# Adaptive-norm transformer blocks with attention, Fourier mixing, expert routing and convolution

A Trainium2 kernel in Tile, and a series of changes to it. Each change is traced through the code, then its result is given.

The kernel runs 256 tokens of width 1024 through an adaptive-norm block with latent attention, Fourier mixing and 32 routed experts, then through blocks with joint attention, a convolution and feed-forward layers. Projections go through `proj`, which loads weight blocks, splits the weights into high and low F32R parts, takes activations already split the same way, and accumulates three TensorE products per 128-row slice and token tile in PSUM; VectorE and ScalarE evacuate the results. Modulation rows are computed by the generators `section_pe` and `section`, queued in `Background` and advanced by `tick` between weight blocks. Buffers are tagged tiles from pools with a fixed number of slots, and the framework derives every semaphore wait and slot release from the recorded accesses. Before any of this a short prologue loads the conditioning vectors, constants from `K_misc` and the small vectors and computes the first modulation `ab1` directly.

## The inputs

The reference program's inputs, by name, type and shape:

~~~text
x: float32 [1, 256, 1024]
c: float32 [1, 1024]
positions: int32 [1, 256]
w_ada: float32 [1, 1024, 6144]
b_ada: float32 [1, 6144]
g_norm_mix: float32 [1, 1024]
w_in: float32 [1, 1024, 3104]
g_q_lat: float32 [1, 256]
g_kv_lat: float32 [1, 256]
w_uq: float32 [1, 256, 8, 96]
w_uk: float32 [1, 256, 8, 64]
w_uv: float32 [1, 256, 8, 64]
w_branch_attn: float32 [1, 512, 1024]
w_branch_fourier: float32 [1, 512, 1024]
b_gates: float32 [1, 2048]
w_out: float32 [1, 1024, 1024]
g_norm_ffn: float32 [1, 1024]
w_router_group: float32 [1, 1024, 4]
b_router_group: float32 [1, 4]
w_router_expert: float32 [1, 1024, 4, 8]
b_router_expert: float32 [1, 4, 8]
w_expert_gate: float32 [1, 32, 1024, 256]
w_expert_up: float32 [1, 32, 1024, 256]
w_expert_down: float32 [1, 32, 256, 1024]
w_ada_final: float32 [1024, 2048]
b_ada_final: float32 [2048]
g_norm_final: float32 [1024]
c_2: float32 [1, 1024]
ctx_2: float32 [1, 256, 1024]
c_ctx_2: float32 [1024]
mod_w_2: float32 [2, 1024, 9216]
mod_b_2: float32 [2, 9216]
norm_g_2: float32 [2, 3, 1024]
ffn_w_gate_2: float32 [2, 2, 1024, 2816]
ffn_w_up_2: float32 [2, 2, 1024, 2816]
ffn_w_down_2: float32 [2, 2, 2816, 1024]
attn_w_in_2: float32 [1, 1024, 3072]
attn_w_out_2: float32 [1, 1024, 1024]
na_rpb_2: float32 [1, 8, 15, 31]
diff_lambda_2: float32 [1, 4, 64]
diff_subln_g_2: float32 [1, 128]
conv_w_in_2: float32 [1, 1024, 3072]
conv_w_out_2: float32 [1, 1024, 1024]
conv_w_2: float32 [1, 3, 1024]
final_g_2: float32 [1024]
~~~

## The kernel

This version passes the check below. Parts that the changes do not touch are left out, as marked.

~~~python
import math
from contextlib import ExitStack, nullcontext
import numpy as np
import concourse.bass as bass
import concourse.tile as tile
from concourse import mybir
F32 = mybir.dt.float32
F32R = mybir.dt.float32r
I32 = mybir.dt.int32
ALU = mybir.AluOpType
AF = mybir.ActivationFunctionType
AX = mybir.AxisListType
D = 1024
T = 256
KD = 8
NE = 32
CAP = 64
DFF = 2816
EPS = 1e-6
THETA = 10000.0
def shape_constants():
    f = np.float32
    c = {}
    ident = np.eye(128)
    tri = (np.arange(128)[:, None] < np.arange(128)[None, :])
    d = np.arange(64)
    ang = 2 * np.pi * np.outer(d, d) / 64
    cd = np.zeros((128, 256))
    for g in range(2):
        s = slice(64 * g, 64 * g + 64)
        cd[s, 64 * g:64 * g + 64] = np.cos(ang) / 8
        cd[s, 128 + 64 * g:192 + 64 * g] = -np.sin(ang) / 8
    inv1 = (np.float32(THETA) ** (-np.arange(0, 32, 2, dtype=np.float32) / np.float32(32))).astype(f)
    rows = np.concatenate([inv1, np.arange(32, 0, -1), np.arange(4, 0, -1), 64.0 * np.arange(32), np.arange(32),
                           256.0 * np.arange(8)])
    slot = 128.0 * np.arange(16)[None, :] + np.arange(128)[:, None]
    qc = np.arange(64)
    start = np.clip(qc - 8, 0, 48)
    out = ~((qc[None, :] >= start[:, None]) & (qc[None, :] < start[:, None] + 16))
    sel = np.zeros((128, 2, 2))
    for h in range(2):
        for r in range(2):
            sel[64 * h + r, h, r] = sel[64 * h + 32 + r, h, r] = 1
    c["K_misc"] = np.concatenate(
        [ident, tri, cd, np.broadcast_to(rows, (128, rows.size)), sel.reshape(128, 4), slot], axis=1).astype(f)
    s = np.arange(256)
    ang = 2 * np.pi * (np.outer(s, s) % 256) / 256
    c["K_cs"] = (np.concatenate([np.cos(ang), np.sin(ang)], axis=1) / 16).astype(f)
    c["K_iota"] = np.broadcast_to(np.arange(256), (128, 256)).astype(f).copy()
    c["K_colout"] = np.concatenate([out[::-1], out[::-1]], axis=0).astype(np.int32)
    c["K_flip"] = np.kron(np.eye(2), np.eye(64)[::-1]).astype(f)
    t = np.arange(256)
    inv2 = (np.float32(THETA) ** (-np.arange(16, dtype=np.float32) / np.float32(16))).astype(f)
    a2 = np.concatenate([(t // 64).astype(f)[:, None] * inv2, (t % 64).astype(f)[:, None] * inv2], axis=1)
    c["K_rope2"] = np.stack([np.cos(a2.astype(np.float64)), np.sin(a2.astype(np.float64))], axis=1).astype(f)
    return c
NROW = 16 + 32 + 4 + 32 + 32 + 8
class Pool:
    def __init__(self, p, bufs):
        self.p, self.bufs = p, bufs
    def tile(self, shape, dt, tag=None, name=None, bufs=1):
        tag = tag or name
        return self.p.tile(list(shape), dt, tag=tag, name=name or tag, bufs=self.bufs.get(tag, bufs))
class Turns:
    def __init__(self, *pools):
        self.n = {}
        self.use(*pools)
    def use(self, *pools):
        self.pools = [(p[0], p[2:]) for p in pools for _ in range(p[1])]
    def tile(self, shape, dt, tag):
        i = self.n.get(tag, 0)
        self.n[tag] = i + 1
        p, own = self.pools[i % len(self.pools)]
        return p.tile(shape, dt, tag=own[0] if own else tag)
class Joined:
    def __init__(self, *parts):
        self.parts = parts
    def __getitem__(self, idx):
        a, c = idx
        j = c.start // 256
        return self.parts[j][a, slice(c.start - 256 * j, c.stop - 256 * j)]
class Background:
    def __init__(self):
        self.q, self.done, self.frac, self.hold = [], set(), 0.0, 0
        self.ctx = nullcontext
    def add(self, name, gen):
        self.q.append((name, gen))
    def step(self, n=1.0):
        if self.hold:
            self.hold -= 1
            return
        self.frac += n
        while self.frac >= 1 and self.q:
            self.frac -= 1
            self.one()
        self.frac = min(self.frac, 1.0)
    def one(self):
        name, gen = self.q[0]
        try:
            with self.ctx():
                next(gen)
        except StopIteration:
            self.q.pop(0)
            self.done.add(name)
    def need(self, *names):
        while not all(n in self.done for n in names):
            self.one()
def body(tc, A, out, dbg=None, stop=None):
    nc = tc.nc
    V, S, P, PE = nc.vector, nc.scalar, nc.gpsimd, nc.tensor
    es = ExitStack()
    dbg = dbg or (lambda n, ap: None)
    def dbg2(n, xs_):
        for t in range(2):
            dbg(n + str(t), xs_[t])
    def pool(stack, name, bufs=None, **k):
        return Pool(stack.enter_context(tc.tile_pool(name=name, bufs=1, **k)), bufs or {})
# ... lines 118 to 126 left out
    e0 = es.enter_context(ExitStack())
    c0p = pool(e0, "c0")
    nmm = [0, 6]
    def pmm(shape=(128, 512), dt=F32):
        nmm[0] = (nmm[0] + 1) % nmm[1]
        return psp.tile(shape, dt, tag="mm" if nmm[0] < 4 else "fl")
    def pfl(shape=(128, 512), dt=F32):
        return psp.tile(shape, dt, tag="fl")
    def ptr(shape=(128, 512), dt=F32):
        return psp.tile(shape, dt, tag="tr")
    def half(h):
        return slice(512 * h, 512 * h + 512)
    def tok(t):
        return slice(128 * t, 128 * t + 128)
    cc = cst.tile([128, 3, 8], F32, name="cc")
    for i, n in enumerate(["c", "c_2", "c_ctx_2"]):
        src = A[n] if n == "c_ctx_2" else A[n][0]
        (P if i else nc.sync).dma_start(cc[:, i, :], src.rearrange("(p j) -> p j", j=8))
    cact = cst.tile([128, 3, 8], F32, name="cact")
    for i in range(3):
        S.activation(cact[:, i, :], cc[:, i, :], AF.Silu)
    cs1 = c0p.tile([128, 8, 32], F32, name="cs1")
    cs2 = c0p.tile([128, 8, 32], F32, name="cs2")
    for t_, cols in ((cs1, [0]), (cs2, [1, 2])):
        V.memset(t_, 0.0)
        for i, ci in enumerate(cols):
            V.tensor_copy(t_[:, :, i], cact[:, ci, :])
    ident = cst.tile([128, 128], F32, name="ident")
    S.dma_start(ident, A["K_misc"][:, 0:128])
    misc = c0p.tile([128, 384 + NROW + 4], F32, name="misc")
    S.dma_start(misc, A["K_misc"][:, 128:512 + NROW + 4])
    tri, cdm = misc[:, 0:128], misc[:, 128:384]
    o = 384
    def nextcols(n):
        nonlocal o
        o += n
        return misc[:, o - n:o]
    inv1, desc32, desc4, base64, iota32, off256 = (nextcols(n) for n in (16, 32, 4, 32, 32, 8))
    sel = nextcols(4).rearrange("p (h r) -> p h r", h=2)
    sel_r = cst.tile([128, 2, 2], F32R, name="sel_r")
    V.tensor_copy(sel_r, sel)
    iota = c0p.tile([128, 256], F32, name="iota")
    ones = c0p.tile([128, 128], F32, name="ones")
    V.memset(ones, 1.0)
    one_r = cst.tile([128, 1], F32R, name="one_r")
    V.tensor_copy(one_r, ones[:, 0:1])
    stag = c0p.tile([128, 128], F32, name="stag")
    where = {}
    small = []
    ncol = 0
    for names, ap in ((("b_sh1", "b_sc1"), A["b_ada"][0, 0:2048].rearrange("(k p) -> k p", p=128)),
                      (("g_mix",), A["g_norm_mix"][0].rearrange("(k p) -> k p", p=128)),
                      (("g_q",), A["g_q_lat"][0].rearrange("(k p) -> k p", p=128)),
                      (("g_kv",), A["g_kv_lat"][0].rearrange("(k p) -> k p", p=128)),
                      ([f"g2_{i}{j}" for i in range(2) for j in range(3)],
                       A["norm_g_2"].rearrange("i j (k p) -> (i j k) p", p=128)),
                      (("subln",), A["diff_subln_g_2"]),
                      ([f"conv{j}" for j in range(3)], A["conv_w_2"][0].rearrange("j (k p) -> (j k) p", p=128))):
        n = ap.shape[0]
        small.append((stag[ncol:ncol + n], ap))
        for i, name in enumerate(names):
            where[name] = (ncol + i * (n // len(names)), n // len(names))
        ncol += n
    colv = cst.tile([128, ncol], F32, name="colv")
    def gcol(name):
        c0, n = where[name]
        return colv[:, c0:c0 + n]
    bg, fl = Background(), Background()
    rows = {}
    def gemv_pe(w2d, c0, st):
        ps = pmm()
        wv = w2d.rearrange("(p j) n -> p j n", j=8)
        for j in range(8):
            raw = rawp.tile([128, 1024], F32, tag="raw")
            nc.sync.dma_start(raw, wv[:, j, c0:c0 + 1024])
            for h in range(2):
                g = 2 * h + j % 2
                PE.matmul(ps[32 * g:32 * g + 32, :], st[:, j, :], raw[:, half(h)], start=j < 2, stop=j > 5)
            if j % 2 and j < 7:
                yield None
        yield ps
    def section_pe(name, w2d, c0, b1d, cidx):
        n = len(cidx)
        row = drp.tile([n, 1024], F32, name=f"row_{name}")
        for i in range(n):
            rows[name, i] = row[i:i + 1]
        for pg in gemv_pe(w2d, c0, cs1 if n == 1 else cs2):
            yield
        cp = [sm.tile([128, 512], F32R, tag=tag) for tag in ("rhi", "rlo")]
        split(pg, *cp)
        br = sm.tile([2, 1024], F32, name="gvb")
        nc.sync.dma_start(br[0:n], b1d[c0:c0 + 1024].rearrange("(o n) -> o n", o=1).to_broadcast([n, 1024]))
        for h in range(2):
            ps = ptr((n, 512))
            for i, c_ in enumerate(cp):
                PE.matmul(ps, sel_r[:, h, 0:n], c_, start=i == 0, stop=i == 1)
            V.tensor_tensor(br[0:n, half(h)], br[0:n, half(h)], ps, op=ALU.add)
        P.dma_start(row, br[0:n])
    def gemv(w2d, c0, b1d, cidx, early):
        accs = []
        for _ in cidx:
            acc = accp.tile([128, 1024], F32, tag="acc")
# ... lines 229 to 232 left out
        for j in range(8):
            raw = (rawp if early else mrawp).tile([128, 1024], F32, tag="raw")
# ... lines 235 to 238 left out
    def section(name, w2d, c0, b1d, cidx, early=False):
        for accs in gemv(w2d, c0, b1d, cidx, early):
            yield
        for i, acc in enumerate(accs):
            row = drp.tile([1, 1024], F32, name=f"row_{name}{i}")
            rows[name, i] = row
            rs = sm.tile([2, 1024], F32, name="gvb")[0:1]
            for h in range(2):
                hi = sm.tile([128, 512], F32R, tag="rhi")
                lo = sm.tile([128, 512], F32R, tag="rlo")
# ... lines 249 to 255 left out
    def want(name, *a, pe=False, **k):
        bg.add(name, (section_pe if pe else section)(name, *a, **k))
    def bcrow(name, i=0):
        t = bcp.tile([128, 1024], F32, tag="bc")
        nc.sync.dma_start(t, rows[name, i].to_broadcast([128, 1024]))
        return t
    def ab(nsh, nsc, i, g, tag):
        st = sm.tile([16, 128], F32, name="abst", bufs=2)
        nc.sync.dma_start(st[0:8], rows[nsh, i].rearrange("o (k p) -> (o k) p", p=128))
        nc.sync.dma_start(st[8:16], rows[nsc, i].rearrange("o (k p) -> (o k) p", p=128))
        ps = ptr((128, 16))
        PE.transpose(ps, st, ident[:16, :16])
        r = sm.tile([128, 2, 8], F32, name=tag, bufs=2)
        V.scalar_tensor_tensor(r[:, 0, :], ps[:, 8:16], 1.0, g, op0=ALU.add, op1=ALU.mult)
        V.tensor_copy(r[:, 1, :], ps[:, 0:8])
        return r
    def rsqrt(v, n):
        z = sm.tile([128, n], F32, name=f"rs_z{n}", bufs=3)
        w = sm.tile([128, n], F32, name=f"rs_w{n}", bufs=3)
        vs = [v]
        for i in range(2):
            q = sm.tile([128, n], F32, name=f"rs_q{i}{n}", bufs=3)
# ... lines 278 to 290 left out
    def rms(xt, perm=False):
        xh = xhp.tile([128, 1024], F32, tag="xh")
        r = rms_r(xt, xh)
        if perm:
            V.tensor_scalar(xh.rearrange("t (j p) -> t j p", j=8), xt.rearrange("t (p j) -> t j p", j=8), r, -0.125, op0=ALU.mult, op1=ALU.mult)
        else:
            for h in range(2):
                V.tensor_scalar(xh[:, half(h)], xt[:, half(h)], r, -0.125, op0=ALU.mult, op1=ALU.mult)
        return xh
    def rms_r(xt, tmp):
        ss = sm.tile([128, 2], F32, name="ss", bufs=3)
        for h in range(2):
            S.activation(tmp[:, half(h)], xt[:, half(h)], AF.Square, scale=1.0 / 32, accum_out=ss[:, h:h + 1])
        v = sm.tile([128, 1], F32, name="rs_v", bufs=3)
        V.tensor_scalar(v, ss[:, 0:1], ss[:, 1:2], EPS, op0=ALU.add, op1=ALU.add)
        return rsqrt(v, 1)
    def tr4(src, k0, nk=4, alloc=ptr):
        ps = alloc((128, nk, 128))
        for k in range(nk):
            PE.transpose(ps[:, k, :], src[:, 128 * (k0 + k):128 * (k0 + k) + 128], ident)
        return ps
    def affine(i, dst, src, a, b):
        if i % 2:
            V.tensor_scalar(dst, src, a, b, op0=ALU.mult, op1=ALU.add)
        else:
            S.activation(dst, src, AF.Identity, scale=a, bias=b)
    def split(src, hi, lo):
        S.copy(hi, src)
        return V.tensor_tensor(lo, src, hi.bitcast(F32), op=ALU.subtract)
    def xpair(w, ntok, tag="xT"):
        return [(w.tile([128, 4, ntok], F32R, tag=tag + "h"), w.tile([128, 4, ntok], F32R, tag=tag + "l")) for _ in range(2)]
    def percol(pairs):
        return [(hi[:, k, :], lo[:, k, :]) for hi, lo in pairs for k in range(4)]
    def norm_T(w, xx, mod, alloc=ptr, wu=None):
        pairs = xpair(w, 256)
        for t in range(2):
            xh = rms(xx[t])
            for b in range(2):
                ps = tr4(xh, 4 * b, alloc=alloc)
                u = (wu or w).tile([128, 4, 128], F32, tag="u", bufs=2)
                for k in range(4):
                    affine(k, u[:, k, :], ps[:, k, :], mod[:, 0, 4 * b + k:4 * b + k + 1], mod[:, 1, 4 * b + k:4 * b + k + 1])
                last = split(u, pairs[b][0][:, :, tok(t)], pairs[b][1][:, :, tok(t)])
        bg.ctx = lambda: tc.issue_after(last.ins)
        return percol(pairs)
    def wrows(w2d, k0, nk, c0, n):
        return w2d[128 * k0:128 * (k0 + nk), c0:c0 + n].rearrange("(k p) n -> p k n", p=128)
    def wtile(w, w2d, k0, nk, c0, n, rawp=rawp):
# ... lines 339 to 341 left out
        for k in range(0, nk, step):
            m = min(step, nk - k)
            raw = rawp.tile([128, m, n * len(ws)], F32, tag="raw")
            for j, src in enumerate(ws):
                nc.sync.dma_start(raw[:, :, n * j:n * j + n], wrows(src, k0 + k, m, c0, n))
            hi = w.tile([128, m, n * len(ws)], F32R, tag="whi")
            lo = w.tile([128, m, n * len(ws)], F32R, tag="wlo")
# ... lines 349 to 351 left out
    def mm3(ps, xh, xl, wh, wl, start, stop):
        PE.matmul(ps, xh, wh, start=start, stop=False)
        PE.matmul(ps, xh, wl, start=False, stop=False)
        PE.matmul(ps, xl, wh, start=False, stop=stop)
    def tick(rate):
        bg.step(rate)
        fl.step(FLD)
    def proj(w, xT, w2d, c0, n, groups, rate=0.0, pre=None, blocks=None):
        blocks = blocks or list(range(0, len(xT), 4))
        last = blocks[-1] + 3
        res = {}
        ws = {}
        for g, tts in enumerate(groups):
            for t in tts:
                res[t] = pmm((128, n))
            for kb in blocks:
                if g == 0:
                    tick(rate)
                    ws[kb] = wtile(w, w2d, kb, 4, c0, n)
                for i in range(4):
                    for t in tts:
                        xh, xl = xT[kb + i]
                        mm3(res[t], xh[:, tok(t)], xl[:, tok(t)], *ws[kb][i], kb + i == blocks[0], kb + i == last and pre is None)
            if pre is not None:
                for t in tts:
                    pre(res[t])
        return res
    def resid(w, xt, cs_, ps, gate, s=None, tag="pr", bufs=2):
        tm = w.tile([128, 512], F32, tag=tag, bufs=bufs)
        if s is None:
            V.tensor_tensor(tm, ps, gate[:, cs_], op=ALU.mult)
        else:
            V.scalar_tensor_tensor(tm, ps, s, gate[:, cs_], op0=ALU.mult, op1=ALU.mult)
        V.tensor_tensor(xt[:, cs_], xt[:, cs_], tm, op=ALU.add)
    w_ada, b_ada, w_fin, b_fin = A["w_ada"][0], A["b_ada"][0], A["w_ada_final"], A["b_ada_final"]
    mw, mb = A["mod_w_2"], A["mod_b_2"]
    x = [xp.tile([128, 1024], F32, tag="x") for _ in range(2)]
    ab1 = cst.tile([128, 2, 8], F32, name="ab1")
    bm = sm.tile([128, 8], F32, name="bm")
    for s_ in (1, 0):
        for ps in gemv_pe(w_ada, 1024 * s_, cs1):
            pass
        cp = sm.tile([128, 512], F32, tag=("rlo", "rhi")[s_])
        S.copy(cp, ps)
        if s_:
            for t in range(2):
                nc.sync.dma_start(x[t], A["x"][0, tok(t), :])
            for dst, src in small:
                nc.sync.dma_start(dst, src)
            ps = ptr((128, ncol))
            PE.transpose(ps, stag[:ncol, :], ident[:ncol, :ncol])
            V.tensor_copy(colv, ps)
            V.scalar_tensor_tensor(bm, gcol("b_sc1"), 1.0, gcol("g_mix"), op0=ALU.add, op1=ALU.mult)
        ps = ptr((128, 8))
        for k in range(8):
            PE.matmul(ps[:, k:k + 1], cp[:, tok(k % 4)], sel[:, k // 4, 0:1], start=True, stop=True)
        if s_:
            V.tensor_tensor(ab1[:, 0, :], ps, gcol("g_mix"), op=ALU.mult)
            V.tensor_tensor(ab1[:, 0, :], ab1[:, 0, :], bm, op=ALU.add)
        else:
            V.tensor_tensor(ab1[:, 1, :], ps, gcol("b_sh1"), op=ALU.add)
    srcs = {"a": (w_ada, b_ada, [0]), "f": (w_fin, b_fin, [0]), "m": (mw[0], mb[0], [1, 2])}
    for n, src, s_, on_pe in FIRST:
        w_, b_, ci = srcs[src]
        want(n, w_, 1024 * s_, b_, ci, **{"pe" if on_pe else "early": True})
    for i in range(2):
        for s_ in range(0 if i else 3, 9):
            want(f"m{i}_{s_}", mw[i], 1024 * s_, mb[i], [1, 2] if i == 0 and s_ < 5 else [1])
    e1 = es.enter_context(ExitStack())
    w = pool(e1, "w1", dict(whi=4, wlo=4, xTh=2, xTl=2, zn=2, qk=2, pr=2, pT=3, acc=1))
    uT = norm_T(w, x, ab1, pmm)
    w_in = A["w_in"][0]
    R1 = BG1
    brow = w.tile([4, 512], F32, tag="pr")
    nc.sync.dma_start(brow, A["b_gates"].rearrange("o (g n) -> (o g) n", g=4))
    bh = w.tile([4, 512], F32R, name="bh")
    bl = w.tile([4, 512], F32R, name="bl")
    split(brow, bh, bl)
    sel4 = w.tile([4, 4], F32R, name="sel4")
    V.tensor_copy(sel4, ident[0:4, 0:4])
    pos_i = w.tile([128, 2], I32, name="pos_i")
    with nc.allow_non_contiguous_dma("256 positions"):
        nc.sync.dma_start(pos_i, A["positions"][0].rearrange("(t p) -> p t", p=128))
    pos = w.tile([128, 2], F32, name="pos")
    V.tensor_copy(pos, pos_i)
    ang = w.tile([128, 2, 16], F32, name="ang")
    for t in range(2):
        V.tensor_scalar(ang[:, t, :], inv1, pos[:, t:t + 1], None, op0=ALU.mult)
    trig = w.tile([128, 2, 2, 16], F32, name="trig")
# ... lines 441 to 448 left out
    MAGIC = 12582912.0
    for i, shift in enumerate([math.pi / 2, 0.0]):
        kk = w.tile([128, 2, 16], F32, name="kk")
        red = w.tile([128, 2, 16], F32, name="red", bufs=2)
# ... lines 453 to 464 left out
    def rope(dst, src, nh):
        cb = cos1.rearrange("p t (o f) -> p t o f", o=1).to_broadcast([128, 2, nh, 16])
        sb = sin1.rearrange("p t (o f) -> p t o f", o=1).to_broadcast([128, 2, nh, 16])
        x1, x2 = src[:, :, :, 0:16], src[:, :, :, 16:32]
        ta, tb, td = (w.tile([128, 2, nh, 16], F32, tag="pT") for _ in range(3))
        te = w.tile([128, 2, nh, 16], F32, tag="pr")
        V.tensor_tensor(ta, x1, cb, op=ALU.mult)
        V.tensor_tensor(tb, x2, sb, op=ALU.mult)
        V.tensor_tensor(td, x2, cb, op=ALU.mult)
        V.tensor_tensor(te, x1, sb, op=ALU.mult)
        V.tensor_tensor(dst[:, :, :, 0:16], ta, tb, op=ALU.subtract)
        V.tensor_tensor(dst[:, :, :, 16:32], td, te, op=ALU.add)
# ... lines 477 to 479 left out
    wq = w.tile([128, 2, 768], F32, tag="gates", bufs=2)
    nc.sync.dma_start(wq, A["w_uq"][0].rearrange("(k p) h d -> p k (h d)", p=128))
    wkv = w.tile([128, 2, 2, 512], F32, tag="gates", bufs=2)
# ... lines 483 to 485 left out
    ss = w.tile([128, 4], F32, name="ss4")
    zn = [w.tile([128, 512], F32, tag="zn") for t in range(2)]
# ... lines 488 to 497 left out
    znT = accp.tile([128, 4, 256], F32, tag="acc")
# ... lines 499 to 506 left out
    kr0 = w.tile([128, 2, 1, 32], F32, name="kr0")
    for t in range(2):
        V.tensor_copy(kr0[:, t, 0, :], pskr[t])
    kr = w.tile([128, 2, 1, 32], F32, name="kr")
    rope(kr, kr0, 1)
    qf = w.tile([128, 2, 8, 96], F32, name="qf")
    kf = w.tile([128, 2, 8, 96], F32, name="kf")
    vf = [w.tile([128, 512], F32, tag="zn") for t in range(2)]
# ... lines 515 to 531 left out
    fin = [xhp.tile([128, 512], F32, tag="xh") for _ in range(2)]
    for t in range(2):
        S.copy(fin[t], psf[t])
    cs = accp.tile([128, 2, 512], F32, tag="acc")
    nc.sync.dma_start(cs, A["K_cs"].rearrange("(t p) n -> p t n", p=128))
    fT = []
    def fourier(c):
        ps = pmm()
        for t in range(2):
            PE.matmul(ps, fin[t][:, 128 * c:128 * c + 128], cs[:, t, :], start=t == 0, stop=t == 1)
        f1 = w.tile([128, 512], F32, tag="f1")
        S.copy(f1, ps)
        ps2 = pmm((128, 256))
        PE.matmul(ps2, cdm[:, 0:128], f1[:, 0:256], start=True, stop=False)
        PE.matmul(ps2, cdm[:, 128:256], f1[:, 256:512], start=False, stop=True)
        pair = (w.tile([128, 256], F32R, tag="fTh", bufs=4), w.tile([128, 256], F32R, tag="fTl", bufs=4))
        split(ps2, *pair)
        fT.append(pair)
    gates = [w.tile([128, 2048], F32, tag="gates", bufs=2) for _ in range(2)]
    def gate_chunk(g):
        def pre(ps):
            PE.matmul(ps, sel4[:, g:g + 1].to_broadcast([4, 128]), bh, start=False, stop=False)
            PE.matmul(ps, sel4[:, g:g + 1].to_broadcast([4, 128]), bl, start=False, stop=True)
        pss = proj(w, uT, w_in, 1056 + 512 * g, 512, [[0, 1]], R1, pre)
        for t in range(2):
            S.copy(gates[t][:, 512 * g:512 * g + 512], pss[t])
    scale = 96.0 ** -0.5
    aT = []
    for hp in range(4):
        pTs = []
        for h in (2 * hp, 2 * hp + 1):
# ... lines 563 to 566 left out
            qk = w.tile([96, 2, 256], F32, tag="qk")
# ... lines 568 to 572 left out
            nm = w.tile([128, 2], F32, name="nm", bufs=2)
            sums = w.tile([128, 2], F32, name="sums", bufs=2)
            V.tensor_reduce(nm, ps, axis=AX.X, op=ALU.max)
            V.tensor_scalar(nm, nm, -scale, None, op0=ALU.mult)
            pr = w.tile([128, 2, 256], F32, tag="pr")
# ... lines 578 to 586 left out
            pT = w.tile([128, 2, 256], F32, tag="pT")
# ... lines 588 to 597 left out
        pair = (w.tile([128, 256], F32R, tag="aTh", bufs=4), w.tile([128, 256], F32R, tag="aTl", bufs=4))
# ... lines 599 to 607 left out
    rw = c0p.tile([128, 8, 36], F32, name="rw")
    nc.sync.dma_start(rw[:, :, 0:4], A["w_router_group"][0].rearrange("(p j) n -> p j n", j=8))
    nc.sync.dma_start(rw[:, :, 4:36], A["w_router_expert"][0].rearrange("(p j) g e -> p j (g e)", j=8))
    rb = c0p.tile([1, 36], F32, name="rb")
    nc.sync.dma_start(rb[:, 0:4], A["b_router_group"])
    nc.sync.dma_start(rb[:, 4:36], A["b_router_expert"].rearrange("o g e -> o (g e)"))
    bg.need("sh2", "sc2")
    A2 = c0p.tile([128, 8], F32, name="A2")
    B2 = c0p.tile([128, 8], F32, name="B2")
    g2 = c0p.tile([128, 8], F32, name="g2")
    nc.sync.dma_start(B2, rows["sh2", 0].rearrange("o (p j) -> (o p) j", j=8))
    nc.sync.dma_start(A2, rows["sc2", 0].rearrange("o (p j) -> (o p) j", j=8))
    nc.sync.dma_start(g2, A["g_norm_ffn"][0].rearrange("(p j) -> p j", j=8))
    V.scalar_tensor_tensor(A2, A2, 1.0, g2, op0=ALU.add, op1=ALU.mult)
    mrg = [w.tile([128, 1024], F32, tag="qk"[t] + "f") for t in range(2)]
    mT = xpair(w, 256)
    for h in range(2):
        pa = proj(w, aT, A["w_branch_attn"][0], 512 * h, 512, [[0, 1]], R1)
        pf = proj(w, fT, A["w_branch_fourier"][0], 512 * h, 512, [[0, 1]], R1)
        for t in range(2):
            tm = w.tile([128, 512], F32, tag="pr")
# ... lines 629 to 631 left out
            ps = tr4(mrg[t], 4 * h)
            split(ps, mT[h][0][:, :, tok(t)], mT[h][1][:, :, tok(t)])
    bg.need("gt1")
    gt1 = bcrow("gt1")
    mT = percol(mT)
    for h in range(2):
        po = proj(w, mT, A["w_out"][0], 512 * h, 512, [[0, 1]], R1)
        for t in range(2):
            resid(w, x[t], half(h), po[t], gt1)
    bg.need("m0_0", "m0_1")
    mdc = ab("m0_0", "m0_1", 1, gcol("g2_00"), "md1")
    e1.close()
    if stop == "h1":
# ... lines 645 to 652 left out
    xc = [xcp.tile([128, 1024], F32, tag="xc") for _ in range(2)]
    tT = [w.tile([128, 4, 256], F32, tag="raw") for _ in range(2)]
    tT_d = drp.tile([128, 8, 256], F32, name="tT_d")
    xq = [(w.tile([128, 1024], F32R, name=f"xqh{t}"), w.tile([128, 1024], F32R, name=f"xql{t}")) for t in range(2)]
    slotid = w.tile([128, 16], F32, name="slotid")
    nc.sync.dma_start(slotid, A["K_misc"][:, 512 + NROW + 4:])
    xhs = []
    for t in range(2):
        xh = rms(x[t], perm=True)
        for b in range(2):
            ps = tr4(xh, 4 * b)
            for k in range(4):
                j = 4 * b + k
                affine(k, tT[b][:, k, tok(t)], ps[:, k, :], A2[:, j:j + 1], B2[:, j:j + 1])
        xhs.append(xh)
    for t in range(2):
        nc.sync.dma_start(xc[t], A["ctx_2"][0, tok(t), :])
    def st(shape, name):
        return w.tile(shape, F32, name=name)
    def bro(ap2, n):
        return ap2.rearrange("p (t o) -> p t o", o=1).to_broadcast([128, 2, n])
    def rowc(ap, n):
        return ap.rearrange("p (o n) -> p o n", o=1).to_broadcast([128, 2, n])
    lg = ptr((128, 2, 36))
# ... lines 677 to 680 left out
    def first_max(v, n, desc, name, oh):
        mx = st([128, 2], name + "m")
        V.tensor_reduce(mx, v, axis=AX.X, op=ALU.max)
        V.tensor_tensor(oh, v, bro(mx, n), op=ALU.is_equal)
        V.tensor_tensor(oh, oh, rowc(desc, n), op=ALU.mult)
        mi = st([128, 2], name + "i")
        V.tensor_reduce(mi, oh, axis=AX.X, op=ALU.max)
        V.tensor_tensor(oh, oh, bro(mi, n), op=ALU.is_equal)
        return mx
    BIG = 1e30
# ... lines 691 to 697 left out
    O = st([128, 2, 2, 32], "O")
# ... lines 699 to 702 left out
    M = st([128, 2, 32], "M")
# ... lines 704 to 724 left out
    def router_rest():
        dia = w.tile([128, 4, 128], F32, tag="csg")
# ... lines 727 to 757 left out
    cmb_h = w.tile([128, 2, 32], F32R, name="cmb_h")
    cmb_l = w.tile([128, 2, 32], F32R, name="cmb_l")
    cnt_i = w.tile([128, 1], I32, name="cnt_i")
# ... lines 761 to 763 left out
    wg_, wu_, wd_ = A["w_expert_gate"][0], A["w_expert_up"][0], A["w_expert_down"][0]
    def onehot(dst, tmp, a0, a1, s1, s2):
        V.tensor_scalar(tmp, a0, s1, None, op0=ALU.is_equal)
        V.scalar_tensor_tensor(dst, a1, s2, tmp, op0=ALU.is_equal, op1=ALU.add)
    def load_gu(e_gate, e_up, b):
        raw = ering.tile([128, 2, 2, 256], F32, tag="raw")
        for i, src in enumerate((e_gate, e_up)):
            nc.sync.dma_start(raw[:, i], src.rearrange("(p j) n -> p j n", j=8)[:, 2 * b:2 * b + 2, :])
        return raw
    def load_dn(e_down, s_):
        raw = ering.tile([128, 1024], F32, tag="raw")
        nc.sync.dma_start(raw, e_down.rearrange("(p s) n -> p s n", s=2)[:, s_])
        return raw
    def hidden(pg, wcol, pre="", bufs=2):
        sg = w.tile([128, 256], F32, tag=pre + "sg", bufs=bufs)
        S.activation(sg, pg[:, 0:256], AF.Silu)
        hh = w.tile([128, 2, 128], F32, tag=pre + "hh", bufs=bufs)
        V.scalar_tensor_tensor(hh, pg[:, 256:512].rearrange("t (p s) -> t s p", s=2), wcol,
                               sg.rearrange("t (p s) -> t s p", s=2), op0=ALU.mult, op1=ALU.mult)
        return hh
    def hidden_T(hh, pre="", bufs=2):
        ps = ptr((128, 2, 128))
        for s_ in range(2):
            PE.transpose(ps[:, s_, :], hh[:, s_, :], ident)
        hT = w.tile([128, 2, 128], F32, tag=pre + "hT", bufs=bufs)
        V.tensor_copy(hT, ps)
        return hT
    def gather(g):
        for t in range(2):
            tmp = w.tile([128, 256], F32, tag="oh2")
            Sg = w.tile([128, 256], F32R, tag="Sg")
            onehot(Sg, tmp, iota, iota, ddg[:, t, g:g + 1], ddg[:, 2 + t, g:g + 1])
            Ss[g].append(Sg)
        for k2 in range(0, 8, 2):
            ps = pmm((128, 2, 256))
            for k in (k2, k2 + 1):
# ... lines 800 to 804 left out
                xg = w.tile([128, 256], F32, tag="XG")
                affine(k, xg, ps[:, k - k2, :], A2[:, k:k + 1], B2[:, k:k + 1])
                XGs[g].append(xg)
    def slot_weights(g):
        ps = ptr((128, 2, 2))
        for pl in range(2):
            p = 2 * g + pl
            n = 0
            for t in range(2):
                for c_ in (cmb_h, cmb_l):
                    PE.matmul(ps[:, pl, :], Ss[g][t][:, tok(pl)], c_[:, t, 2 * p:2 * p + 2], start=n == 0, stop=n == 3)
                    n += 1
        V.tensor_copy(wslot[0:64, 2 * g:2 * g + 2], ps[0:64, :, 0])
        V.tensor_copy(wslot[64:128, 2 * g:2 * g + 2], ps[64:128, :, 1])
    def overflow():
        most = nc.values_load(cnt_i[0:1, 0:1], min_val=0, max_val=T)
        with tc.If(most > CAP):
            for t in range(2):
                for h in range(2):
                    ox = w.tile([128, 512], F32, tag="o_w", bufs=2)
                    V.tensor_tensor(ox, xq[t][0][:, half(h)].bitcast(F32), xq[t][1][:, half(h)].bitcast(F32), op=ALU.add)
                    ps = tr4(ox, 0)
                    ot = w.tile([128, 4, 128], F32, tag="o_w", bufs=2)
# ... lines 828 to 830 left out
            ecur = w.tile([128, 1], F32, name="ecur")
            V.memset(ecur, -1.0)
            with tc.For_i(0, NE, 1) as e:
                V.tensor_scalar(ecur, ecur, 1.0, None, op0=ALU.add)
                pick = w.tile([128, 32], F32, name="o_pick")
                V.tensor_scalar(pick, iota32, ecur, None, op0=ALU.is_equal)
                we = w.tile([128, 2], F32, name="o_we")
                so = w.tile([128, 2, 32], F32, name="o_so")
# ... lines 839 to 843 left out
                for t in range(2):
                    pg = ptr()
                    for k in range(8):
                        ot = w.tile([128, 128], F32, name="o_t")
                        nc.sync.dma_start(ot, tT_d[:, k, tok(t)])
                        ow = w.tile([128, 2, 256], F32, tag="o_w", bufs=2)
# ... lines 850 to 853 left out
                    for h in range(2):
                        py = ptr()
                        for f in range(2):
                            ow = w.tile([128, 512], F32, tag="o_w", bufs=2)
# ... lines 858 to 860 left out
    hid = drp.tile([128, 22, 256], F32, name="hid")
    def ctx_up():
        wg, wu = A["ffn_w_gate_2"][0, 0], A["ffn_w_up_2"][0, 0]
        for fc in range(0, 22, 2):
            pss = []
            for src in (wg, wu):
# ... lines 867 to 875 left out
                if src is wg:
                    sg = w.tile([128, 2, 256], F32, tag="csg")
# ... lines 878 to 883 left out
    def expert_down(p):
        wdn = [[load_dn(wd_[e], s_) for e in (2 * p, 2 * p + 1)] for s_ in range(2)]
        hT = hidden_T(hhs[p])
        tmp = w.tile([128, 256], F32, tag="oh2")
        ST = w.tile([128, 256], F32R, tag="ST", bufs=2)
        onehot(ST, tmp, drow[:, 0, :], drow[:, 1, :], slotid[:, p:p + 1], slotid[:, p:p + 1])
        ys = []
        for h in range(2):
# ... lines 892 to 896 left out
            ys.append([w.tile([128, 512], F32R, tag=tag) for tag in ("yh", "yl")])
# ... lines 898 to 906 left out
    for g in range(8):
# ... lines 908 to 911 left out
        XG = XGs[g]
        for pl in range(2):
# ... lines 914 to 919 left out
            if p == 10:
                bg.need("scf", "shf")
                ering.use((rawp, RAW), (w, EW), (xhp, 2, "xh"))
                scb, shb = (accp.tile([128, 1024], F32, tag="acc") for _ in range(2))
                gfb = ering.tile([128, 1024], F32, tag="raw")
# ... lines 925 to 948 left out
    def final_norm():
        for t in range(2):
            xh = xhp.tile([128, 1024], F32, tag="xh")
            r = rms_r(x[t], xh)
            for h in range(2):
                V.scalar_tensor_tensor(xh[:, half(h)], x[t][:, half(h)], r, scb[:, half(h)], op0=ALU.mult, op1=ALU.mult)
                V.tensor_tensor(x[t][:, half(h)], xh[:, half(h)], shb[:, half(h)], op=ALU.add)
    def ctx_down():
        for h in range(2):
            ps = [pfl() for _ in range(2)]
            for f in range(0, 22, 2):
                hr = rawp.tile([128, 2, 256], F32, tag="raw")
                nc.sync.dma_start(hr, hid[:, f:f + 2, :])
                hi, lo = (w.tile([128, 2, 256], F32R, tag="csg") for _ in range(2))
# ... lines 963 to 972 left out
    def ffn(i, f, xT, gate, rate):
        wg, wu, wd = A["ffn_w_gate_2"][i, f], A["ffn_w_up_2"][i, f], A["ffn_w_down_2"][i, f]
        hT = []
        for fc in range(0, 22, 4):
            nf = min(4, 22 - fc)
            hs = [w.tile([128, 512], F32, tag="sg", bufs=3) for _ in range(2)]
# ... lines 979 to 996 left out
            for s2 in range(0, nf, 2):
# ... lines 998 to 1001 left out
                hi = w.tile([128, 2, 256], F32R, tag="hTh")
                lo = w.tile([128, 2, 256], F32R, tag="hTl")
# ... lines 1004 to 1033 left out
        def gate():
            bg.need(names[2])
            return bcrow(names[2])
# ... lines 1037 to 1068 left out
    lv = mrawp.tile([128, 4, 64], F32, tag="raw")
    nc.sync.dma_start(lv.rearrange("p a d -> p (a d)"), A["diff_lambda_2"].rearrange("o a d -> o (a d)").to_broadcast([128, 256]))
    lp = w.tile([128, 2, 64], F32, name="lp")
    V.tensor_tensor(lp, lv[:, 0:4:2, :], lv[:, 1:4:2, :], op=ALU.mult)
    ls = w.tile([128, 2], F32, name="ls")
    V.tensor_reduce(ls, lp, axis=AX.X, op=ALU.add)
    S.activation(ls, ls, AF.Exp)
    nlam = w.tile([128, 1], F32, name="nlam")
    V.tensor_tensor(nlam, ls[:, 1:2], ls[:, 0:1], op=ALU.subtract)
    V.tensor_scalar(nlam, nlam, -lam_init, None, op0=ALU.add)
    subg = w.tile([128, 1], F32, name="subg")
    V.tensor_scalar(subg, gcol("subln"), 1.0 - lam_init, None, op0=ALU.mult)
    rt = w.tile([128, 2, 2, 32], F32, name="rt2")
    nc.sync.dma_start(rt, A["K_rope2"].rearrange("(t p) i f -> p t i f", p=128))
    colout = w.tile([128, 64], I32, name="colout")
    nc.sync.dma_start(colout, A["K_colout"])
    flip = w.tile([128, 128], F32, name="flip")
    nc.sync.dma_start(flip, A["K_flip"])
    neg = w.tile([128, 64], F32, name="neg")
# ... lines 1088 to 1090 left out
    qT = {n: w.tile([128, 4, 256], F32, name=n) for n in ("qa", "qb")}
    kT = {n: w.tile([128, 4, 512], F32, name=n) for n in ("ka", "kb")}
    vv = {n: [w.tile([128, 512], F32, tag=n) for _ in range(4)] for n in ("va", "vb")}
    w_ai = A["attn_w_in_2"][0]
    def qkv(n, c0):
        pss = proj(wp, xT, w_ai, c0, 512, [[0, 1]] if n[0] == "q" else [[0, 1], [2, 3]], BG3)
        for t, ps in pss.items():
# ... lines 1098 to 1100 left out
            tk = xhp.tile([128, 512], F32, tag="xh")
            if n[1] == "b" and t < 2:
# ... lines 1103 to 1105 left out
                for dst, f1, f2, op in ((d1, cb, sb, ALU.subtract), (d2, sb, cb, ALU.add)):
                    ta = w.tile([128, 8, 32], F32, tag="pr")
                    tb = w.tile([128, 8, 32], F32, tag="pr")
# ... lines 1109 to 1118 left out
    ss8 = w.tile([128, 8], F32, name="ss8")
    dnb = bcp.tile([128, 2, 512], F32, tag="bc")
    dn = [dnb[:, t, :] for t in range(2)]
    for h in range(4):
        pT = xcp.tile([128, 4, 256], F32, tag="xc")
        for t in range(2):
            prs, rs = [], []
            for m in range(2):
# ... lines 1127 to 1129 left out
                nm = w.tile([128, 1], F32, name="nm", bufs=4)
                V.tensor_reduce(nm, ps, axis=AX.X, op=ALU.max)
                V.tensor_scalar(nm, nm, -0.125, None, op0=ALU.mult)
                pr = w.tile([128, 512], F32, tag="pr")
                su = w.tile([128, 1], F32, name="su", bufs=4)
# ... lines 1135 to 1155 left out
    for t in range(2):
# ... lines 1157 to 1159 left out
        u = ff.tile([128, 4, 128], F32, tag="u", bufs=2)
# ... lines 1161 to 1163 left out
    for hp in range(4):
        pTs = [xcp.tile([128, 4, 256], F32, tag="xc") for _ in range(2)]
        bias = []
        for i in range(2):
            h = 2 * hp + i
            bi = w.tile([128, 6, 64], F32, tag="bias", bufs=2)
            for u_ in range(2):
                src = bass.AP(tensor=rpb.tensor, offset=rpb.offset + h * 465 - 48 + (5 - u_) * 31, ap=[[1, 64], [31, 6], [1, 64]])
                nc.sync.dma_start(bi[64 * u_:64 * u_ + 64], src)
            V.tensor_scalar(bi, bi, 8.0, None, op0=ALU.mult)
            V.copy_predicated(bi, colout.rearrange("p (o n) -> p o n", o=1).to_broadcast([128, 6, 64]),
                              neg.rearrange("p (o n) -> p o n", o=1).to_broadcast([128, 6, 64]))
            bias.append(bi)
        for t in range(2):
            for i in range(2):
# ... lines 1179 to 1183 left out
                pr = w.tile([128, 512], F32, tag="pr")
                nm = w.tile([128, 1], F32, name="nm", bufs=4)
                V.tensor_reduce(nm, ps, axis=AX.X, op=ALU.max)
                V.tensor_scalar(nm, nm, -0.125, None, op0=ALU.mult)
                su = w.tile([128, 1], F32, name="su", bufs=4)
# ... lines 1189 to 1191 left out
                S.copy(pTs[i][:, :, tok(t)], tr4(pr, 0))
        po = pmm((128, 256))
        for c in range(4):
            for i in range(2):
                h = 2 * hp + i
                PE.matmul(po[64 * i:64 * i + 64, :], vv["va"][c][:, 64 * h:64 * h + 64], pTs[i][:, c, :], start=c == 0, stop=c == 3)
        split(po, mT[0][0][:, hp, :], mT[0][1][:, hp, :])
    mT = percol(mT)
    bg.need("m0_5")
    gt = bcrow("m0_5")
    for h in range(2):
        pss = proj(wp, mT, A["attn_w_out_2"][0], 512 * h, 512, [[0, 1]], BG3, blocks=[4, 0])
        for t in range(2):
            resid(w, x[t], half(h), pss[t], gt)
    e3.close()
    if stop == "attn":
        dbg2("x", x)
        return es.close()
    lat_ffn(0, 1, 6, "g2_02", BG4)
    lat_ffn(1, 0, 0, "g2_10", BG4)
    bg.need("m1_3", "m1_4")
    md = ab("m1_3", "m1_4", 0, gcol("g2_11"), "md0")
    bg.hold = 4
    w = pool(e3, "w5", dict(whi=4 - FFB, wlo=4 - FFB))
    wp = Turns((ff, FFB), (w, 4 - FFB))
    xT = norm_T(ff, x, md)
    w_ci = A["conv_w_in_2"][0]
    uT = w.tile([128, 8, 258], F32, name="uT")
    P.memset(uT[:, :, 0:1], 0.0)
    P.memset(uT[:, :, 257:258], 0.0)
    vT = w.tile([128, 8, 256], F32, name="vT")
    for h in range(2):
        uk = [w.tile([128, 512], F32, tag="uk", bufs=4) for t in range(2)]
        pc = proj(wp, xT, w_ci, 1024 + 512 * h, 512, [[0, 1]], 1.0)
        for t in range(2):
            S.copy(uk[t], pc[t])
        ph = proj(wp, xT, w_ci, 2048 + 512 * h, 512, [[0, 1]], 1.0)
        for t in range(2):
            V.tensor_tensor(uk[t], ph[t], uk[t], op=ALU.mult)
            S.copy(uT[:, 4 * h:4 * h + 4, 1 + 128 * t:129 + 128 * t], tr4(uk[t], 0))
        for k in range(4 * h, 4 * h + 4):
            for j in range(3):
                c0 = where[f"conv{j}"][0] + k
                cw = colv[:, c0:c0 + 1]
                if j == 0:
                    V.tensor_scalar(vT[:, k, :], uT[:, k, 0:256], cw, None, op0=ALU.mult)
                else:
                    V.scalar_tensor_tensor(vT[:, k, :], uT[:, k, j:j + 256], cw, vT[:, k, :], op0=ALU.mult, op1=ALU.add)
    mT2 = xpair(w, 256, "m")
    for h in range(2):
        pb = proj(wp, xT, w_ci, 512 * h, 512, [[0, 1]], 1.0)
        for t in range(2):
            bgt = w.tile([128, 512], F32, tag="uk", bufs=4)
            S.copy(bgt, pb[t])
            ps = tr4(bgt, 0)
            u = ff.tile([128, 4, 128], F32, tag="u", bufs=2)
            V.tensor_tensor(u, ps, vT[:, 4 * h:4 * h + 4, tok(t)], op=ALU.mult)
            split(u, mT2[h][0][:, :, tok(t)], mT2[h][1][:, :, tok(t)])
    bg.need("m1_5")
    gt = bcrow("m1_5")
    mT2 = percol(mT2)
    for h in range(2):
        pss = proj(wp, mT2, A["conv_w_out_2"][0], 512 * h, 512, [[0, 1]], 1.0)
        for t in range(2):
            resid(w, x[t], half(h), pss[t], gt)
    e3.close()
    lat_ffn(1, 1, 6, "g2_12", BG4)
    fgb = mrawp.tile([128, 1024], F32, tag="raw")
    nc.sync.dma_start(fgb, A["final_g_2"].rearrange("(o n) -> o n", o=1).to_broadcast([128, 1024]))
    V.tensor_scalar(fgb, fgb, -0.125, None, op0=ALU.mult)
    for t in range(2):
        xh = xhp.tile([128, 1024], F32, tag="xh")
# ... lines 1264 to 1268 left out
RAW, EW, AWB, FFB, YB = 8, 4, 3, 2, 2
LAG = 1
FLR, BGE, FLD, FL0 = 0.65, 1.0, 0.8, 3
BG1, BG2, BG3, BG4 = 2.0, 1.0, 1.2, 0.8
PIF = 2
TAIL = 2
XGN = 9
FIRST = (("gt1", "a", 2, 1), ("sh2", "a", 3, 1), ("sc2", "a", 4, 1), ("m0_0", "m", 0, 1), ("m0_1", "m", 1, 1), ("gt2", "a", 5, 0), ("m0_2", "m", 2, 1), ("scf", "f", 1, 1), ("shf", "f", 0, 1))
_INS = ['x', 'c', 'positions', 'w_ada', 'b_ada', 'g_norm_mix', 'w_in', 'g_q_lat', 'g_kv_lat', 'w_uq', 'w_uk', 'w_uv',
        'w_branch_attn', 'w_branch_fourier', 'b_gates', 'w_out', 'g_norm_ffn', 'w_router_group', 'b_router_group',
        'w_router_expert', 'b_router_expert', 'w_expert_gate', 'w_expert_up', 'w_expert_down', 'w_ada_final',
        'b_ada_final', 'g_norm_final', 'c_2', 'ctx_2', 'c_ctx_2', 'mod_w_2', 'mod_b_2', 'norm_g_2', 'ffn_w_gate_2',
        'ffn_w_up_2', 'ffn_w_down_2', 'attn_w_in_2', 'attn_w_out_2', 'na_rpb_2', 'diff_lambda_2', 'diff_subln_g_2',
        'conv_w_in_2', 'conv_w_out_2', 'conv_w_2', 'final_g_2']
_OUTS = [((1, 256, 1024), 'float32')]
def kernel(**inputs):
# ... lines 1285 to 1288 left out
    arrays, A = {}, {}
    given = {n: np.ascontiguousarray(inputs[n]) for n in _INS}
    given.update(shape_constants())
    for name, a in given.items():
        arrays[f"in_{name}_dram"] = a
        A[name] = nc.dram_tensor(f"in_{name}_dram", a.shape, mybir.dt.from_np(a.dtype), kind="ExternalInput").ap()
    shape, dtype = _OUTS[0]
    out = nc.dram_tensor("out_0_dram", shape, mybir.dt.from_np(np.dtype(dtype)), kind="ExternalOutput").ap()
    with _tile.TileContext(nc) as tc:
# ... lines 1298 to 1301 left out
~~~

## The check

Each version is built for the chip and then run in the instruction-level simulator with its race detector on. The run must end, and the outputs must be finite and agree with the reference within bounds. A version can fail by a data race (a PSUM bank conflict among them), a semaphore race, a deadlock, NaN or inf, wrong values, a read of memory that it has not written, or a refusal by the build. The simulator fills memory that was never written with NaN and refuses most reads of bytes that still belong to an earlier tile. Tile gives a tile its slot at its first write; tiles of one tag take their slots in the order in which the code first writes them, while other ready work may be reordered; a deadlock over slots is found when the kernel is built.

## Change 1, to the kernel above

This one passes the check and is taken as given; a later change starts from it.

~~~diff
--- before.py
+++ after.py
@@ -635,7 +635,7 @@
     gt1 = bcrow("gt1")
     mT = percol(mT)
     for h in range(2):
-        po = proj(w, mT, A["w_out"][0], 512 * h, 512, [[0, 1]], R1)
+        po = proj(w, mT, A["w_out"][0], 512 * h, 512, [[0], [1]] if h else [[0, 1]], R1)
         for t in range(2):
             resid(w, x[t], half(h), po[t], gt1)
     bg.need("m0_0", "m0_1")
@@ -1200,7 +1200,7 @@
     bg.need("m0_5")
     gt = bcrow("m0_5")
     for h in range(2):
-        pss = proj(wp, mT, A["attn_w_out_2"][0], 512 * h, 512, [[0, 1]], BG3, blocks=[4, 0])
+        pss = proj(wp, mT, A["attn_w_out_2"][0], 512 * h, 512, [[0], [1]] if h else [[0, 1]], BG3, blocks=[4, 0])
         for t in range(2):
             resid(w, x[t], half(h), pss[t], gt)
     e3.close()
@@ -1251,7 +1251,7 @@
     gt = bcrow("m1_5")
     mT2 = percol(mT2)
     for h in range(2):
-        pss = proj(wp, mT2, A["conv_w_out_2"][0], 512 * h, 512, [[0, 1]], 1.0)
+        pss = proj(wp, mT2, A["conv_w_out_2"][0], 512 * h, 512, [[0], [1]] if h else [[0, 1]], 1.0)
         for t in range(2):
             resid(w, x[t], half(h), pss[t], gt)
     e3.close()
@@ -1268,8 +1268,8 @@
     es.close()
 RAW, EW, AWB, FFB, YB = 8, 4, 3, 2, 2
 LAG = 1
-FLR, BGE, FLD, FL0 = 0.65, 1.0, 0.8, 3
-BG1, BG2, BG3, BG4 = 2.0, 1.0, 1.2, 0.8
+FLR, BGE, FLD, FL0 = 0.6, 1.0, 0.8, 3
+BG1, BG2, BG3, BG4 = 2.3, 1.0, 1.2, 0.8
 PIF = 2
 TAIL = 2
 XGN = 9
~~~

## Change 2, on top of change 1

~~~diff
--- before.py
+++ after.py
@@ -54,6 +54,12 @@
     a2 = np.concatenate([(t // 64).astype(f)[:, None] * inv2, (t % 64).astype(f)[:, None] * inv2], axis=1)
     c["K_rope2"] = np.stack([np.cos(a2.astype(np.float64)), np.sin(a2.astype(np.float64))], axis=1).astype(f)
     return c
+SMALL = (("b_sh1", "b_sc1"), ("g_mix",), ("g_q",), ("g_kv",), [f"g2_{i}{j}" for i in range(2) for j in range(3)], ("subln",),
+         [f"conv{j}" for j in range(3)])
+def packed(a):
+    small = (a["b_ada"][0, 0:2048], a["g_norm_mix"], a["g_q_lat"], a["g_kv_lat"], a["norm_g_2"], a["diff_subln_g_2"], a["conv_w_2"])
+    return {"P_c": np.stack([np.reshape(a[n], (128, 8)) for n in ("c", "c_2", "c_ctx_2")], axis=1),
+            "P_small": np.concatenate([np.reshape(v, (-1, 128)) for v in small])}
 NROW = 16 + 32 + 4 + 32 + 32 + 8
 class Pool:
     def __init__(self, p, bufs):
@@ -152,9 +158,7 @@
         for i, ci in enumerate(cols):
             V.tensor_copy(t_[:, :, i], cact[:, ci, :])
     ident = cst.tile([128, 128], F32, name="ident")
-    S.dma_start(ident, A["K_misc"][:, 0:128])
     misc = c0p.tile([128, 384 + NROW + 4], F32, name="misc")
-    S.dma_start(misc, A["K_misc"][:, 128:512 + NROW + 4])
     tri, cdm = misc[:, 0:128], misc[:, 128:384]
     o = 384
     def nextcols(n):
@@ -164,29 +168,19 @@
     inv1, desc32, desc4, base64, iota32, off256 = (nextcols(n) for n in (16, 32, 4, 32, 32, 8))
     sel = nextcols(4).rearrange("p (h r) -> p h r", h=2)
     sel_r = cst.tile([128, 2, 2], F32R, name="sel_r")
-    V.tensor_copy(sel_r, sel)
     iota = c0p.tile([128, 256], F32, name="iota")
     ones = c0p.tile([128, 128], F32, name="ones")
     V.memset(ones, 1.0)
     one_r = cst.tile([128, 1], F32R, name="one_r")
     V.tensor_copy(one_r, ones[:, 0:1])
-    stag = c0p.tile([128, 128], F32, name="stag")
+    ncol = A["P_small"].shape[0]
+    stag = c0p.tile([ncol, 128], F32, name="stag")
     where = {}
-    small = []
-    ncol = 0
-    for names, ap in ((("b_sh1", "b_sc1"), A["b_ada"][0, 0:2048].rearrange("(k p) -> k p", p=128)),
-                      (("g_mix",), A["g_norm_mix"][0].rearrange("(k p) -> k p", p=128)),
-                      (("g_q",), A["g_q_lat"][0].rearrange("(k p) -> k p", p=128)),
-                      (("g_kv",), A["g_kv_lat"][0].rearrange("(k p) -> k p", p=128)),
-                      ([f"g2_{i}{j}" for i in range(2) for j in range(3)],
-                       A["norm_g_2"].rearrange("i j (k p) -> (i j k) p", p=128)),
-                      (("subln",), A["diff_subln_g_2"]),
-                      ([f"conv{j}" for j in range(3)], A["conv_w_2"][0].rearrange("j (k p) -> (j k) p", p=128))):
-        n = ap.shape[0]
-        small.append((stag[ncol:ncol + n], ap))
+    o = 0
+    for names, n in zip(SMALL, (16, 8, 2, 2, 48, 1, 24)):
         for i, name in enumerate(names):
-            where[name] = (ncol + i * (n // len(names)), n // len(names))
-        ncol += n
+            where[name] = (o + i * (n // len(names)), n // len(names))
+        o += n
     colv = cst.tile([128, ncol], F32, name="colv")
     def gcol(name):
         c0, n = where[name]
@@ -394,12 +388,14 @@
         cp = sm.tile([128, 512], F32, tag=("rlo", "rhi")[s_])
         S.copy(cp, ps)
         if s_:
+            nc.sync.dma_start(ident, A["K_misc"][:, 0:128])
+            nc.sync.dma_start(stag, A["P_small"])
+            nc.sync.dma_start(misc, A["K_misc"][:, 128:512 + NROW + 4])
+            V.tensor_copy(sel_r, sel)
             for t in range(2):
                 nc.sync.dma_start(x[t], A["x"][0, tok(t), :])
-            for dst, src in small:
-                nc.sync.dma_start(dst, src)
             ps = ptr((128, ncol))
-            PE.transpose(ps, stag[:ncol, :], ident[:ncol, :ncol])
+            PE.transpose(ps, stag, ident[:ncol, :ncol])
             V.tensor_copy(colv, ps)
             V.scalar_tensor_tensor(bm, gcol("b_sc1"), 1.0, gcol("g_mix"), op0=ALU.add, op1=ALU.mult)
         ps = ptr((128, 8))
@@ -1289,6 +1285,7 @@
     arrays, A = {}, {}
     given = {n: np.ascontiguousarray(inputs[n]) for n in _INS}
     given.update(shape_constants())
+    given.update(packed(given))
     for name, a in given.items():
         arrays[f"in_{name}_dram"] = a
         A[name] = nc.dram_tensor(f"in_{name}_dram", a.shape, mybir.dt.from_np(a.dtype), kind="ExternalInput").ap()
~~~

The change packs the small vectors into `P_small` on the host, loads them into `stag` with one DMA, and moves the loads of `ident` and `misc` and the copy into `sel_r` into the `if s_:` block. Two things are to be checked: whether every read of `ident`, `misc` and `sel_r` comes after its write in the code, and whether the rows of `P_small` match the offsets in `where`.

`for s_ in (1, 0):` takes `s_ = 1` first, so the block runs on the first pass. Ahead of it the loop runs only `gemv_pe` on `cs1` and the copy into `cp`. Inside it the DMAs into `ident`, `stag` and `misc` precede `V.tensor_copy(sel_r, sel)` and `PE.transpose(ps, stag, ident[:ncol, :ncol])`. The matmuls on `sel[:, k // 4, 0:1]` follow the block, and `section_pe`, which reads `sel_r`, is queued by `want` after the loop. The view `sel` was cut as columns 508:512 of `misc` before `o = 0`, and the DMA fills 640 - 128 = 512 columns. Every read follows its write, so the framework orders each read after it.

`np.reshape(v, (-1, 128))` puts 128 consecutive elements in a row, with the vectors in the order of `SMALL`. Rows number 2048/128 = 16, then 8, two 256-wide latents at 2 each, six norms times 8 = 48, 1, and three taps times 8 = 24. Offsets are 0, 16, 24, 26, 28, 76 and 77, in total 101. The transpose gives 101 columns, 404 bytes of a 2 KiB bank, matching `colv` and `where`.

Verdict: it passes the check.

Result: the version passed the check.

## Change 3, on top of change 2

~~~diff
--- before.py
+++ after.py
@@ -145,9 +145,7 @@
     def tok(t):
         return slice(128 * t, 128 * t + 128)
     cc = cst.tile([128, 3, 8], F32, name="cc")
-    for i, n in enumerate(["c", "c_2", "c_ctx_2"]):
-        src = A[n] if n == "c_ctx_2" else A[n][0]
-        (P if i else nc.sync).dma_start(cc[:, i, :], src.rearrange("(p j) -> p j", j=8))
+    nc.sync.dma_start(cc, A["P_c"])
     cact = cst.tile([128, 3, 8], F32, name="cact")
     for i in range(3):
         S.activation(cact[:, i, :], cc[:, i, :], AF.Silu)
~~~

The change replaces the three DMAs that fill `cc` from `c`, `c_2` and `c_ctx_2` by one DMA on `nc.sync` from the host-packed `P_c`. Two things are to be checked: whether `P_c[p, i, j]` holds element `8 * p + j` of the vector that `cc[:, i, :]` held before, and whether each Silu activation that reads `cc` waits for the whole of that one DMA.

`packed` reshapes `c`, `c_2` and `c_ctx_2` to (128, 8), so row p holds elements 8p to 8p + 7, and `np.stack` with `axis=1` puts vector i at `[:, i, :]`. The three old loads used `rearrange("(p j) -> p j", j=8)`, which sends element 8p + j to partition p, column j, with i over the same names in the same order. `P_c` is (128, 3, 8), the shape of `cc`: 24 floats or 96 bytes per partition, 12,288 bytes in all. The DMA fills `cc` completely with the same values.

That DMA stands before the three runs of `S.activation(cact[:, i, :], cc[:, i, :], AF.Silu)`, so each activation is recorded as reading what the DMA wrote. With 128 as the slowest dimension on both sides, the transfer is spread over 16 engines. The Trainium skill, in "DMA: Bandwidth & Descriptors", says each engine's increment lands after its own data and only the full 16 means everything has landed. The generated wait is for that completion, so all three slices are present before any Silu, and `cs1` and `cs2` receive the same columns.

Verdict: it passes the check.

Result: the version passed the check.

## Change 4, on top of change 2

~~~diff
--- before.py
+++ after.py
@@ -145,9 +145,7 @@
     def tok(t):
         return slice(128 * t, 128 * t + 128)
     cc = cst.tile([128, 3, 8], F32, name="cc")
-    for i, n in enumerate(["c", "c_2", "c_ctx_2"]):
-        src = A[n] if n == "c_ctx_2" else A[n][0]
-        (P if i else nc.sync).dma_start(cc[:, i, :], src.rearrange("(p j) -> p j", j=8))
+    nc.sync.dma_start(cc, A["P_c"])
     cact = cst.tile([128, 3, 8], F32, name="cact")
     for i in range(3):
         S.activation(cact[:, i, :], cc[:, i, :], AF.Silu)
@@ -168,6 +166,7 @@
     inv1, desc32, desc4, base64, iota32, off256 = (nextcols(n) for n in (16, 32, 4, 32, 32, 8))
     sel = nextcols(4).rearrange("p (h r) -> p h r", h=2)
     sel_r = cst.tile([128, 2, 2], F32R, name="sel_r")
+    V.tensor_copy(sel_r, sel)
     iota = c0p.tile([128, 256], F32, name="iota")
     ones = c0p.tile([128, 128], F32, name="ones")
     V.memset(ones, 1.0)
~~~

The change fills `cc` with one DMA from `P_c` and adds a `V.tensor_copy(sel_r, sel)` right after the declaration of `sel_r`, while the copy in the `if s_:` block stays. Two things are to be checked: whether `P_c` has the layout that `cc` had from its three DMAs, and whether the columns of `misc` behind `sel` are written before each copy that reads them.

`packed` reshapes each vector to (128, 8) and stacks on axis 1, so `P_c[p, i, j]` is element 8p + j of vector i. The old `rearrange("(p j) -> p j", j=8)` put that same element at `cc[p, i, j]`, and (128, 3, 8) covers all of `cc`. This place holds.

`nextcols` starts at column 384 and hands out 16 + 32 + 4 + 32 + 32 + 8 = 124 columns, so `sel` is columns 508:512 of `misc`. Those columns are filled by `nc.sync.dma_start(misc, A["K_misc"][:, 128:512 + NROW + 4])`, which stands inside `if s_:` in the later loop. The added `V.tensor_copy(sel_r, sel)` stands between the declaration of `misc` and that loop, where only views of it have been made. The copy therefore has no producer to wait for, and the DMA, coming later in code, must wait for this read to finish; no reordering can put the data first.

VectorE reads `misc` unwritten, which the simulator refuses. The second copy would rewrite all of `sel_r` before `section_pe` reads it, so the values of the early read would not be used; the read itself is the failure.

Verdict: it reads memory that it has not written, or goes out of bounds.

Result: the version read memory that it had not written, or went out of bounds.

~~~text
RuntimeError: Attempt to read data for sbuf tensor misc_98 (id: 11) accessed memory that's uninitialized
~~~
